# A change to a kernel

A Trainium2 kernel in raw Bass for eight cores. Each change is traced through the code before it is run; then its result is given, and at the end why.

## The inputs

From the reference program:

~~~python
D_MODEL = 1024
BATCH = 8
SEQ = 4096
DEPTH = 2
N_A = DEPTH // 2
N_B = DEPTH - N_A
CONV_WIDTH = 3
N_HEADS = 16
HEAD_DIM = D_MODEL // N_HEADS
D_FF = -(-8 * D_MODEL // (3 * 256)) * 256
Q_BLOCK = 128
N_MOD = 6
LN_EPS = 1e-5
DEEPNORM_ALPHA = (2.0 * DEPTH) ** 0.25
DEEPNORM_BETA = (8.0 * DEPTH) ** -0.25
def setup_inputs(seed: int = 0) -> dict:
    key = jax.random.key(seed)
    ks = jax.random.split(key, 24)
    D, F, H = D_MODEL, D_FF, N_HEADS
    nrm = lambda k, shape, scale: jax.random.normal(k, shape, jnp.float32) * scale
    return {
        "x": nrm(ks[0], (BATCH, SEQ, D), 1.0),
        "c": nrm(ks[1], (BATCH, D), 1.0),
        "w_ada": nrm(ks[2], (DEPTH, D, N_MOD * D), 0.5 * D ** -0.5),
        "b_ada": nrm(ks[3], (DEPTH, N_MOD * D), 0.02),
        "conv_w_in": nrm(ks[4], (N_A, D, 3 * D), D ** -0.5),
        "conv_w": nrm(ks[5], (N_A, CONV_WIDTH, D), CONV_WIDTH ** -0.5),
        "conv_w_out": nrm(ks[6], (N_A, D, D), DEEPNORM_BETA * D ** -0.5),
        "w_ada_kv": nrm(ks[7], (D, 2 * D), 0.5 * D ** -0.5),
        "b_ada_kv": nrm(ks[8], (2 * D,), 0.02),
        "w_k": nrm(ks[9], (D, D), D ** -0.5),
        "w_v": nrm(ks[10], (D, D), DEEPNORM_BETA * D ** -0.5),
        "w_f": nrm(ks[11], (D, H), D ** -0.5),
        "b_f": jax.random.uniform(ks[12], (H,), jnp.float32, 1.0, 5.0),
        "attn_w_q": nrm(ks[13], (N_B, D, D), D ** -0.5),
        "attn_w_o": nrm(ks[14], (N_B, D, D), DEEPNORM_BETA * D ** -0.5),
        "ffn_w_gate": nrm(ks[15], (DEPTH, D, F), D ** -0.5),
        "ffn_w_up": nrm(ks[16], (DEPTH, D, F), D ** -0.5),
        "ffn_w_down": nrm(ks[17], (DEPTH, F, D), DEEPNORM_BETA * F ** -0.5),
        "ln1_g": 1.0 + nrm(ks[18], (DEPTH, D), 0.02),
        "ln1_b": nrm(ks[19], (DEPTH, D), 0.02),
        "ln2_g": 1.0 + nrm(ks[20], (DEPTH, D), 0.02),
        "ln2_b": nrm(ks[21], (DEPTH, D), 0.02),
    }
~~~

## The kernel

This version passes the check below. Parts that the changes do not touch are left out, as marked.

~~~python
import numpy as np
import concourse.bass as bass
import concourse.mybir as mybir
from concourse.bass_utils import run_bass_kernel_spmd
F32 = mybir.dt.float32
BF16 = mybir.dt.bfloat16
AF = mybir.ActivationFunctionType
ALU = mybir.AluOpType
D = 1024
S = 4096
NH = 16
DFF = 2816
NFC = DFF // 128
TT = 512
NT = S // TT
KC = D // 128
# ... lines 17 to 21 left out
    for i, _ in enumerate(front):
# ... lines 23 to 26 left out
    for _ in back:
        pass
def halved(steps):
    for _ in steps:
        yield
        yield
def build():
    nc = bass.Bass("TRN2", target_bir_lowering=False)
    pe, act, dve, pool, sp = nc.tensor, nc.scalar, nc.vector, nc.gpsimd, nc.sync
    sem = nc.alloc_semaphore
    A = nc.alloc_sbuf_tensor
    now = [0]
    def din(name, shape, dt=F32):
        return nc.dram_tensor(name, shape, dt, kind="ExternalInput").ap()
# ... lines 41 to 61 left out
    AXS = [nc.dram_tensor("axs%d" % i, [NT, 128, KC * TT], F32).ap() for i in range(3)]
    HS = [nc.dram_tensor("hs%d" % i, [NT, 128, KC * TT], BF16).ap() for i in range(2)]
    HQd = nc.dram_tensor("hqd", [NT, 128, KC * TT], BF16).ap()
    KSd = nc.dram_tensor("ksd", [NH, 68, S], BF16).ap()
    VSd = nc.dram_tensor("vsd", [NH, 128, S // 128, 128], BF16).ap()
    pair = [nc.alloc_psum_tensor("pair%d" % i, [128, 1024], F32) for i in range(4)]
    banks = [pair[i // 2][:, (i % 2) * 512:(i % 2) * 512 + 512] for i in range(8)]
    ident = A("ident_sb", [128, 128], F32)
    identb = A("identb", [128, 128], BF16)
    onesb = A("onesb", [128, 128], BF16)
# ... lines 72 to 86 left out
    def at(name, kb, shape, dt):
        return nc.alloc_sbuf_tensor_at(name, shape, dt, offset=arena0 + int(kb * 1024))
# ... lines 89 to 96 left out
    def flat(t):
        return t[:, :, :].rearrange("p a b -> p (a b)")
# ... lines 99 to 127 left out
    def rbank(key):
        return banks[place[key] % 6]
# ... lines 130 to 134 left out
    pv_s = sem("pv_s")
    def pv_scale(i, src, s):
        dve.tensor_scalar(out=pvec(i), in0=src, scalar1=s, scalar2=None, op0=ALU.mult).then_inc(pv_s, 1)
        npv[0] += 1
    def pv_one_plus(i, src, s):
        dve.tensor_scalar(out=pvec(i), in0=src, scalar1=1.0, scalar2=s, op0=ALU.add, op1=ALU.mult).then_inc(pv_s, 1)
        npv[0] += 1
    def pv_second_norm(l):
        b = 1 + 5 * l
        pv_one_plus(b + 4, mvec(l, 4), 1.0)
        dve.wait_ge(pv_s, npv[0])
        dve.tensor_tensor(out=pvec(b + 2), in0=lvec(0, l), in1=pvec(b + 4), op=ALU.mult).then_inc(pv_s, 1)
        dve.tensor_tensor(out=pvec(b + 3), in0=lvec(1, l), in1=pvec(b + 4), op=ALU.mult).then_inc(pv_s, 1)
        npv[0] += 2
        dve.wait_ge(pv_s, npv[0])
        dve.tensor_tensor(out=pvec(b + 3), in0=pvec(b + 3), in1=mvec(l, 3), op=ALU.add).then_inc(pv_s, 1)
        npv[0] += 1
    c_a_out = [sem("c_aout%d" % i) for i in range(3)]
    c_h_out = sem("c_hout")
    ada_ev = sem("ada_ev")
# ... lines 155 to 160 stand in the diff
        acc = [at("acc%d" % i, 4 * i, [128, 1024], F32) for i in range(2)]
        stg = [at("mstg%d" % i, 8 + 4 * i, [128, 1024], F32) for i in range(5)]
        Win = at("Win", 28, [128, 4, 3, KC, 256], BF16)
        Wout = at("Wout", 76, [128, 4, KC, 256], BF16)
        XT = at("XT", 92, [128, 4, D], F32)
# ... lines 166 to 171 left out
        AXs = [at("AX%d" % i, (162, 178, 146)[i], [128, KC, TT], F32) for i in range(3)]
        RB = at("RB", 194, [128, KC, TT], BF16)
        RS = at("RS", 202, [128, TT], F32)
# ... lines 175 to 192 left out
        cen = sem("c_cen")
        sq_s = sem("c_sq")
        var_s = sem("c_var")
# ... lines 196 to 582 left out
        pe_prog()
        act_prog()
# ... lines 585 to 591 stand in the diff
               src[:, (n // 2) * 256:(n // 2) * 256 + 256].rearrange("(kc p) n -> p kc n", p=128))
    def load_down(l, n):
        load_w(("dn", l, n), Wd[l][:, 2 * n:2 * n + 2, :],
               w_down[l][n * 256:(n + 1) * 256, :].rearrange("(f p) n -> p f n", p=128))
    ffn_sems = {}
    def fsem(name):
        if name not in ffn_sems:
            ffn_sems[name] = sem("f_" + name)
# ... lines 600 to 613 stand in the diff
        a_ld = fsem("a_ld")
        gate_s = fsem("gate")
        up_s = fsem("up")
        sl_s = fsem("silu")
        g_s = fsem("g")
# ... lines 619 to 624 stand in the diff
        lnr = fsem("lnr")
        nrm = fsem("nrm")
        lno = fsem("lno")
        a_out = fsem("aout")
        oT = fsem("oT")
        os_act = fsem("os_act")
        os_dve = fsem("os_dve")
        o_out = [fsem("oout%d" % i) for i in range(2)]
        ring_in = [fsem("ring_in%d" % i) for i in range(3)]
        ring_acc = fsem("ring_acc")
        half_sum = fsem("half_sum")
        half_ev = fsem("half_ev")
        NPIECE = 0 if final else 128
        def half_cols(h):
            v, half = h // 2, h % 2
            return (96 + 8 * v if v < 2 else 48 + 8 * (v - 2)) + 4 * half
        def half_src(p):
            h, kc = p // 8, p % 8
            v, half = h // 2, h % 2
# ... lines 644 to 670 left out
        def free_fo(t, n):
            if n % 2 == 0:
                pe.wait_ge(os_act, 4 * t + n // 2 + 1)
            else:
                pe.wait_ge(os_dve, 4 * t + n // 2 + 1)
        freed["fg"] = lambda l_, t, f: pe.wait_ge(sl_s, NFC * (NT * l_ + t) + f + 1)
        freed["fu"] = lambda l_, t, f: pe.wait_ge(g_s, NFC * (NT * l_ + t) + f + 1)
# ... lines 678 to 682 left out
        def pe_front(t):
            h = Hs[t % 2]
            pe.wait_ge(h_ld[t % 2], 16 * ((T0 + t) // 2 + 1))
            for f in range(NFC):
                for k in range(2):
# ... lines 688 to 690 left out
                    if t == 0 and final and f == 2 and k == 0:
                        pe.wait_ge(ot_s, NT * NH)
                    pe_wait_bank(key)
                    for kc in range(KC):
                        ins = pe.matmul(rbank(key)[:, :], W1[l][:, f // 2 * 2 + k, kc, (f % 2) * 128:(f % 2) * 128 + 128],
# ... lines 696 to 698 left out
                if hf >= 0:
                    pe_wait_bank(("fa", hf))
                    pe.wait_ge(ring_acc, 8 * hf + 8)
                    for j in range(4):
                        ins = pe.matmul(rbank(("fa", hf))[:, j:j + 1], macc[hf % 2][:, j * 128:(j + 1) * 128], onec[:, :],
                                        start=True, stop=True)
# ... lines 705 to 714 stand in the diff
                                    start=(f == 0), stop=(f == NFC - 1))
                ins.then_inc(yc, 1)
# ... lines 717 to 723 stand in the diff
            pe.matmul(banks[6][:, :], onesb[:, :], h[:, 1, :], start=False, stop=True).then_inc(mean_s, 1)
# ... lines 725 to 735 stand in the diff
            if final:
                for n in range(8):
                    s_, half = n // 2, n % 2
                    if n < 2:
                        pe.wait_ge(lno, 8 * (T0 + t) + 4 + 4 * half)
                    pe_wait_bank(("fo", t, n))
                    for k in range(4):
                        ins = pe.transpose(rbank(("fo", t, n))[:, k * 128:(k + 1) * 128],
                                           AX[:, half * 4 + k, s_ * 128:(s_ + 1) * 128], ident[:, :])
                    ins.then_inc(oT, 1)
                    if half == 1:
                        yield
        def act_front(t):
            for f in range(NFC):
                n = NFC * (T0 + t) + f
                act.wait_ge(gate_s, n + 1)
                if n >= 2:
                    act.wait_ge(g_s, n - 1)
# ... lines 754 to 761 stand in the diff
            act.activation(out=RS[:, :], in_=banks[7][:, :], func=AF.Ln, scale=1.0 / D,
                           bias=epsc[:, 0:1]).then_inc(lnr, 1)
            act.wait_ge(lnr, 2 * (T0 + t) + 1)
            act.activation(out=RS[:, :], in_=RS[:, :], func=AF.Exp, scale=-0.5).then_inc(lnr, 1)
            yield
            yield
            for m in range(KC):
                act.wait_ge(nrm, 8 * (T0 + t) + m + 1)
                act.activation(out=AX[:, m, :], in_=AX[:, m, :], func=AF.Identity,
# ... lines 771 to 774 left out
            yield
            if final:
# ... lines 777 to 785 stand in the diff
            a = macc[h % 2]
            if kc == 0 and h >= 2:
# ... lines 788 to 794 left out
                dve.scalar_tensor_tensor(out=a[:, :], in0=mring[p % 3][:, :], scalar=cact[:, kc:kc + 1], in1=a[:, :],
                                         op0=ALU.mult, op1=ALU.add).then_inc(ring_acc, 1)
# ... lines 797 to 802 stand in the diff
                    dve.wait_ge(yc, 8 * (T0 + t))
                dve.tensor_tensor(out=Gt[:, f, :], in0=rbank(("fu", l, t, f))[:, :], in1=SL[n % 2][:, :],
                                  op=ALU.mult).then_inc(g_s, 1)
                if t >= 1 and NFC * (t - 1) + f < NPIECE:
                    dve_piece(NFC * (t - 1) + f)
                hf = half_at(t, f)
                if hf >= 0:
                    c0 = half_cols(hf)
                    dve.wait_ge(half_sum, hf + 1)
                    dve.tensor_tensor(out=modT[:, c0:c0 + 4], in0=rbank(("fa", hf))[:, 0:4], in1=bT[:, c0:c0 + 4],
                                      op=ALU.add).then_inc(half_ev, 1)
                if not final and t == NT - 1 and f == 0:
# ... lines 815 to 818 left out
                    dve.wait_ge(pv_s, npv[0])
                yield
        def dve_two_terms(src, h, k, a):
            dve.wait_ge(acc_s, a)
            dve.tensor_copy(out=h[:, k, :], in_=src[:, :]).then_inc(acc_s, 1)
            dve.wait_ge(acc_s, a + 1)
            dve.tensor_tensor(out=SQ[:, :], in0=src[:, :], in1=h[:, k, :], op=ALU.subtract).then_inc(acc_s, 1)
# ... lines 826 to 832 stand in the diff
                dve.scalar_tensor_tensor(out=AX[:, m, :], in0=rbank(("fd", l, t, m))[:, :], scalar=gvec[:, m:m + 1],
                                         in1=AX[:, m, :], op0=ALU.mult, op1=ALU.add).then_inc(y_used, 1)
                if m > 0:
                    dve.wait_ge(y_used, 8 * (T0 + t) + m + 1)
                    if m > 1:
                        dve.wait_ge(acc_s, a0 + m - 1)
                    dve.tensor_tensor(out=RS[:, :], in0=AX[:, 0, :] if m == 1 else RS[:, :], in1=AX[:, m, :],
# ... lines 840 to 852 stand in the diff
                dve.tensor_tensor(out=RS[:, :] if m == 0 else SQ[:, :], in0=AX[:, m, :], in1=AX[:, m, :],
                                  op=ALU.mult).then_inc(acc_s, 1)
                if m > 0:
# ... lines 856 to 862 stand in the diff
            for m in range(KC):
                dve.tensor_tensor(out=AX[:, m, :], in0=AX[:, m, :], in1=RS[:, :], op=ALU.mult).then_inc(nrm, 1)
                if m % 2 == 1:
                    yield
            for _ in range(3):
                yield
            if final:
# ... lines 870 to 878 stand in the diff
                sp.wait_ge(var_s, T0 + t - 1)
            sp.dma_start(out=flat(Hs[t % 2]), in_=h_in[t]).then_inc(h_ld[t % 2], 16)
        def store(t):
            sp.wait_ge(lno, 8 * (T0 + t) + 8)
            sp.dma_start(out=ax_dst[t], in_=flat(AX)).then_inc(a_out, 16)
        def pool_prog():
            if not final:
# ... lines 886 to 889 left out
            else:
                for t in range(NT):
                    for n in range(8):
                        s_, half = n // 2, n % 2
# ... lines 894 to 900 stand in the diff
            ends = before[3]()
            next(ends)
            load_h(0)
            if not final:
                sp.dma_start(out=flat(AX), in_=ax_in[0]).then_inc(a_ld, 16)
            next(ends)
            load_h(1)
            if final:
                sp.dma_start(out=flat(AX), in_=ax_in[0]).then_inc(a_ld, 16)
            for t in range(1, NT):
                if t + 1 < NT:
                    load_h(t + 1)
                if not final:
# ... lines 914 to 917 left out
                sp.dma_start(out=flat(AX), in_=ax_in[t]).then_inc(a_ld, 16)
# ... lines 919 to 943 left out
    def stage_kv(before):
# ... lines 945 to 957 left out
        a_ld = [sem("k_ald%d" % i) for i in range(2)]
        hk_act = sem("hk_act")
        hk_dve = sem("hk_dve")
        hq_act = sem("hq_act")
        hq_dve = sem("hq_dve")
        hq_out = [sem("hq_out%d" % i) for i in range(2)]
# ... lines 964 to 967 left out
        fb_out = sem("k_fbout")
        k_s = sem("k_k")
        kev_act = sem("k_kev_act")
        kev_dve = sem("k_kev_dve")
        k_out = [sem("k_kout%d" % i) for i in range(2)]
        v_s = sem("k_v")
        vev_act = sem("k_vev_act")
        vev_dve = sem("k_vev_dve")
        v_out = [sem("k_vout%d" % i) for i in range(3)]
# ... lines 977 to 997 left out
        def pe_tile(c):
            HKV = HKVs[c % 2]
# ... lines 1000 to 1020 left out
            for n in range(8):
                s_, half = n // 2, n % 2
# ... lines 1023 to 1028 left out
        def act_hkv(c):
            AX, HKV = AXs[c % 2], HKVs[c % 2]
# ... lines 1031 to 1074 left out
        def dve_hkv(c):
            AX, HKV = AXs[c % 2], HKVs[c % 2]
# ... lines 1077 to 1111 left out
        def dve_tile(c):
# ... lines 1113 to 1128 left out
            for n in range(1, 8, 2):
# ... lines 1130 to 1135 left out
                else:
                    dve.wait_ge(v_out[v % 3], 16 * (v // 3))
                dve.tensor_copy(out=VST[v % 3][:, 8:16, 0:64],
                                in_=rbank(("kv", c, n))[:, :].rearrange("p (h d) -> p h d", d=64)).then_inc(vev_dve, 1)
        def pool_prog():
            pool.wait_ge(up_done, NFC * NT)
# ... lines 1142 to 1148 left out
            for c in range(NT):
                pool.wait_ge(hq_act, 4 * c + 4)
                pool.wait_ge(hq_dve, 4 * c + 4)
                pool.dma_start(out=HQd[c], in_=flat(HQs[c % 2])).then_inc(hq_out[c % 2], 16)
                pool.wait_ge(fb_s, 5 * c + 5)
                pool.dma_start(out=KSd[:, 64:68, c * TT:(c + 1) * TT], in_=FB4[:, :, :]).then_inc(fb_out, 16)
# ... lines 1155 to 1157 left out
            pool.wait_ge(fb_out, 16 * NT)
            for i in range(2):
                pool.wait_ge(hq_out[i], 16 * (NT // 2))
        def sp_prog():
            ends = before[3]()
            for c in range(2):
                next(ends)
                sp.dma_start(out=flat(AXs[c]), in_=AXS[1][c]).then_inc(a_ld[c], 16)
# ... lines 1166 to 1171 stand in the diff
                    sp.wait_ge(hq_act, 4 * c + 4)
                    sp.wait_ge(hq_dve, 4 * c + 4)
                    sp.dma_start(out=flat(AXs[c % 2]), in_=AXS[1][c + 2]).then_inc(a_ld[c % 2], 16)
                sp.wait_ge(kev_act, 4 * c + 4)
                sp.wait_ge(kev_dve, 4 * c + 4)
                for a in range(2):
                    sp.dma_start(out=KS4[a, :, :, c * TT:(c + 1) * TT],
                                 in_=KTs[c % 2][a * 64:(a + 1) * 64, :, :]).then_inc(k_out[c % 2], 16)
                for s_ in range(4):
                    v = 4 * c + s_
                    sp.wait_ge(vev_act, v + 1)
                    sp.wait_ge(vev_dve, v + 1)
                    sp.dma_start(out=VS4[:, :, v, :], in_=VST[v % 3][:, :, :]).then_inc(v_out[v % 3], 16)
            for i in range(2):
                sp.wait_ge(k_out[i], 32 * (NT // 2))
            for i in range(3):
                sp.wait_ge(v_out[i], 16 * ((4 * NT - i + 2) // 3))
        pool_prog()
        sp_prog()
        def all_tiles(tile):
            for c in range(NT):
                yield from tile(c)
        weave(all_tiles(pe_tile), halved(before[0]()), 1, now)
# ... lines 1195 to 1215 stand in the diff
        q_row = [sem("a_qrow%d" % i) for i in range(2)]
        q_s = sem("a_q")
        q_ev = sem("a_qev")
        s_s = sem("a_s")
        exp_s = sem("a_exp")
        pv_s = sem("a_pv")
# ... lines 1222 to 1228 stand in the diff
        cen = sem("a_cen")
        var_s = sem("a_var")
        lnr = sem("a_lnr")
# ... lines 1232 to 1234 left out
        h_out = sem("a_hout")
        g1 = mvec(1, 2)
        NG = [2 * c + 2 for c in range(NT)]
# ... lines 1238 to 1244 stand in the diff
        def group(c, k):
            if k < 2 * c:
                return [(2 * k, 0, 0), (2 * k + 1, 0, TT)]
            if k == 2 * c:
                return [(4 * c, 0, 0), (4 * c + 1, 128, TT), (4 * c + 3, 384, TT + 384)]
# ... lines 1250 to 1276 stand in the diff
                f = nfront(c)
                for m in range(KC):
                    uses.append((c, at_group(c, f + 8 * m), 10 + m, ("y", c - 1, m), (c, at_group(c, f + 8 * m + 7), 10 + m)))
                uses.append((c, at_group(c, f + 64) + 2, 20, ("mean", c - 1, 0), (c, at_group(c, f + 71) + 2, 20)))
                uses.append((c, at_group(c, f + 72), 21, ("var", c - 1, 0), (c, at_group(c, f + 79), 21)))
        for m in range(KC + 2):
            uses.append((NT, m, 0, (("y", NT - 1, m) if m < KC else (("mean", "var")[m - KC], NT - 1, 0)), (NT, m, 0)))
        uses.sort(key=lambda u: u[0:3])
        last = [((-3, 0, 0), None), ((-2, 0, 0), None)]
        side, used_by = {}, {}
        for u in uses:
# ... lines 1288 to 1291 left out
        def sbank(key):
            return banks[6 + side[key]]
        def pe_wait_bank(key):
# ... lines 1295 to 1299 left out
            elif kind == "tr":
                pe.wait_ge(ot_ev, 8 * c + n + 1)
            elif kind == "y":
                pe.wait_ge(y_used, 8 * c + n + 1)
            elif kind == "mean":
                pe.wait_ge(cen, 16 * c + 16)
            else:
                pe.wait_ge(lnr, 2 * c + 1)
        def pe_front(c):
            pe.wait_ge(hq_ld, 16 * c + 16)
            for pr in range(KC):
                for kc in range(KC):
                    if c > 0:
                        yield from until(at_group(c - 1, 8 * pr + kc))
                    if kc == 0:
                        pe_wait_bank(("q", c, pr))
# ... lines 1316 to 1318 left out
        def pe_back(c):
            OT = OTs[c % 2]
            for m in range(KC):
                for kc in range(KC):
                    yield from until(at_y(c, 8 * m + kc))
                    if m == 0 and kc == 0:
                        pe.wait_ge(ot_ev, 8 * c + 8)
# ... lines 1326 to 1329 left out
                ins.then_inc(wo_s, 1)
            yield from until(at_y(c, 64) + 2)
            for m in range(KC):
                yield from until(at_y(c, 64 + m) + 2)
                if m == 0:
                    pe_wait_bank(("mean", c, 0))
                pe.wait_ge(rb_r, 8 * c + m + 1)
                ins = pe.matmul(sbank(("mean", c, 0))[:, :], onesb[:, :], H4[:, m, :], start=(m == 0), stop=(m == KC - 1))
            ins.then_inc(mean_s, 1)
            for m in range(KC):
                yield from until(at_y(c, 72 + m))
                if m == 0:
                    pe_wait_bank(("var", c, 0))
                pe.wait_ge(cen, 16 * c + 2 * m + 2)
                ins = pe.matmul(sbank(("var", c, 0))[:, :], onesb[:, :], H4[:, m, :], start=(m == 0), stop=(m == KC - 1))
            ins.then_inc(var_s, 1)
        def pe_score(c, h, k, i):
            g = NH * c + h
            if k == 0:
                pe.wait_ge(k_in[g % 3], 16 * (g // 3 + 1))
# ... lines 1350 to 1358 stand in the diff
                if j >= 4 * c:
                    ins = pe.matmul(pairs[i % 2][:, col:col + 128], identb[:, :], maskb[:, :], start=False, stop=True)
            ins.then_inc(s_s, 1)
        def pe_value(c, h, k, i):
            g = NH * c + h
            if k == 0:
                pe.wait_ge(v_in[g % 3], 16 * (g // 3 + 1))
# ... lines 1366 to 1376 stand in the diff
            n = 8 * c + pr
            pe.wait_ge(ot_s, 2 * n + 2)
            pe_wait_bank(("tr", c, pr))
            for b in range(4):
                ins = pe.transpose(sbank(("tr", c, pr)).bitcast(BF16)[:, b * 128:(b + 1) * 128], OK[n % 2][:, b, :],
                                   identb[:, :])
            ins.then_inc(tr_s, 1)
        def pe_prog():
            pe.wait_ge(m_in, 16)
            for _ in pe_front(0):
                pass
# ... lines 1388 to 1400 stand in the diff
                for _ in bg:
                    pass
        def beside(c, back, front):
            if c + 1 < NT:
                yield from front(c + 1)
            if c > 0:
# ... lines 1407 to 1412 stand in the diff
                           func=AF.Exp).then_inc(exp_s, 1)
        def act_front(c):
            yield from ()
        def act_back(c):
            yield from until(at_y(c, 79) + 1)
            act.wait_ge(var_s, c + 1)
            if c > 0:
                act.wait_ge(nrm, 8 * c)
            act.activation(out=RS[:, :], in_=sbank(("var", c, 0))[:, :], func=AF.Ln, scale=1.0 / D,
                           bias=epsc[:, 0:1]).then_inc(lnr, 1)
            act.wait_ge(lnr, 2 * c + 1)
            act.activation(out=RS[:, :], in_=RS[:, :], func=AF.Exp, scale=-0.5).then_inc(lnr, 1)
        def act_prog():
            for c in range(NT):
                bg = beside(c, act_back, act_front)
                n = NH * NG[c]
# ... lines 1429 to 1435 left out
        def dve_head(c, h, i):
            g = NH * c + h
            o = banks[4 + g % 2].rearrange("p (b d) -> p b d", b=4)
            dve.wait_ge(pv_s, i + 1)
            dve.reciprocal(out=RL[g % 2][:, :], in_=o[:, :, 64]).then_inc(rl_s, 1)
            if g >= 4 and h % 2 == 0:
                dve.wait_ge(tr_s, g // 2 - 1)
            dve.wait_ge(rl_s, g + 1)
            d0 = (h % 2) * 64
            dve.tensor_tensor(out=OK[g // 2 % 2][:, :, d0:d0 + 64], in0=o[:, :, 0:64],
                              in1=RL[g % 2][:, :].unsqueeze(2).to_broadcast([128, 4, 64]), op=ALU.mult).then_inc(ot_s, 1)
        def dve_turned(c, pr):
            if pr == 0 and c >= 2:
                dve.wait_ge(wo_s, 8 * (c - 1))
            dve.wait_ge(tr_s, 8 * c + pr + 1)
            dve.tensor_copy(out=OTs[c % 2][:, pr, :],
                            in_=sbank(("tr", c, pr)).bitcast(BF16)[:, 0:TT]).then_inc(ot_ev, 1)
        def dve_front(c):
            QT = QTs[c % 2]
            for pr in range(KC):
                if c > 0:
# ... lines 1457 to 1463 stand in the diff
        def dve_back(c):
            for m in range(KC):
                yield from until(at_y(c, 8 * m + 7))
                if m == 0:
                    dve.wait_ge(a_ld, 16 * c + 16)
                    if c > 0:
                        dve.wait_ge(h_out, 16 * c)
                dve.wait_ge(wo_s, 8 * c + m + 1)
                dve.scalar_tensor_tensor(out=AX[:, m, :], in0=sbank(("y", c, m))[:, :], scalar=g1[:, m:m + 1],
                                         in1=AX[:, m, :], op0=ALU.mult, op1=ALU.add).then_inc(y_used, 1)
# ... lines 1474 to 1480 stand in the diff
                                         in1=AX[:, m, :], op0=ALU.mult, op1=ALU.add).then_inc(cen, 1)
                dve.wait_ge(cen, 16 * c + 2 * m + 1)
# ... lines 1483 to 1489 stand in the diff
                dve.tensor_tensor(out=AX[:, m, :], in0=AX[:, m, :], in1=RS[:, :], op=ALU.mult).then_inc(nrm, 1)
# ... lines 1491 to 1496 stand in the diff
            for _ in dve_front(0):
                pass
# ... lines 1499 to 1510 stand in the diff
                for _ in bg:
                    pass
# ... lines 1513 to 1523 stand in the diff
        def load_hq(c):
            if c > 0:
                pool.wait_ge(q_s, 8 * c)
            pool.dma_start(out=flat(HQ), in_=HQd[c]).then_inc(hq_ld, 16)
        def load_row(c):
            if c < 2:
                pool.wait_ge(q_one, c + 1)
            if c >= 2:
                pool.wait_ge(s_s, base[c - 1])
            pool.dma_start(out=QTs[c % 2][64:65, :, :],
                           in_=KSd[:, 65, c * TT:(c + 1) * TT].rearrange("(o h) t -> o h t", o=1)).then_inc(q_row[c % 2], 16)
        def store(c):
            pool.wait_ge(lno, 8 * c + 8)
# ... lines 1537 to 1575 stand in the diff
            sp.wait_ge(wo_s, 8 * (NT - 1))
            sp.wait_ge(h_out, 16)
            yield
            sp.wait_ge(wo_s, 8 * NT)
# ... lines 1580 to 1590 left out
    ends = stage_ffn(0, AXS[0], HS[0], AXS[1], mvec(0, 5), pvec(11), pvec(12), False, ends)
# ... lines 1592 to 1631 left out
~~~

## The check

Each version is built for the chip and then run in the instruction-level simulator with its race detector on. The run must end, and the outputs must be finite and agree with the reference within bounds. A version can fail by a data race, a semaphore race, a deadlock, NaN or inf, wrong values, a read of memory that it has not written, or a refusal by the build. The simulator fills memory that was never written with NaN and refuses most reads of bytes that still belong to an earlier tile.

## Change 1, to the kernel above

~~~diff
--- before.py
+++ after.py
@@ -155,6 +155,14 @@
     m_in = sem("m_in")
     wf_in = sem("wf_in")
     ot_s = sem("a_ot")
+    wo_s = sem("a_wo")
+    k_in = [sem("kin%d" % i) for i in range(3)]
+    v_in = [sem("vin%d" % i) for i in range(3)]
+    KB0 = [at("KBs%d" % i, 8 + i, [68, TT], BF16) for i in range(3)]
+    VB0 = [at("VBs%d" % i, 11 + i, [128, TT // 128, 128], BF16) for i in range(3)]
+    def load_first_heads(h):
+        sp.dma_start(out=KB0[h % 3][:, :], in_=KSd[h, :, 0:TT]).then_inc(k_in[h % 3], 16)
+        sp.dma_start(out=VB0[h % 3][:, :, :], in_=VSd[h, :, 0:TT // 128, :]).then_inc(v_in[h % 3], 16)
     Wq = at("Wq", 28, [128, KC, D], BF16)
     Wo = at("Wo", 144, [128, KC, D], BF16)
     def stage_conv():
@@ -585,7 +593,7 @@
         dve_prog()
         return pe_tail, act_tail, dve_tail, sp_next
     W1 = [at("f%d_W1" % l, 0, [128, 22, KC, 256], BF16) for l in range(2)]
-    Wd = [at("f%d_Wd" % l, (146, 114)[l], [128, NFC, D], BF16) for l in range(2)]
+    Wd = [at("f%d_Wd" % l, (146, 92)[l], [128, NFC, D], BF16) for l in range(2)]
     def load_gate_up(l, n):
         src = (w_gate, w_up)[n % 2][l]
         load_w(("gu", l, n), W1[l][:, n, :, :],
@@ -600,14 +608,18 @@
         return ffn_sems[name]
     def stage_ffn(l, ax_in, h_in, ax_dst, gvec, aG, aB, final, before):
         T0 = NT * l
+        A0 = [28 * t + l * (28 * NT - 18) for t in range(NT)]
         q = "f%d_" % l
         AX = at(q + "AX", (92, 160)[l], [128, KC, TT], F32)
         Hs = [at(q + "H%d" % i, ((108, 116), (184, 176))[l][i], [128, KC, TT], BF16) for i in range(2)]
-        Gt = at(q + "G", (124, 92)[l], [128, NFC, TT], BF16)
+        Gt = at(q + "G", (124, 136)[l], [128, NFC, TT], BF16)
         SL = [at(q + "SL%d" % i, 88 + 2 * i, [128, TT], F32) for i in range(2)]
         RS = at(q + "RS", (194, 200)[l], [128, TT], F32)
         SQ = at(q + "SQ", (196, 202)[l], [128, TT], F32)
         OS = [at(q + "OS%d" % i, 192 + 2 * i, [128, 512], F32) for i in range(2)] if final else []
+        OL = [at("OL%d" % i, 2 * i, [128, 512], F32) for i in range(8)] if final else []
+        def o_buf(t, n):
+            return OL[n] if t == NT - 1 else OS[n % 2]
         macc = [at("macc%d" % i, 190 + 2 * i, [128, 512], F32) for i in range(2)] if not final else []
         mring = [at("mring%d" % i, 198 + 2 * i, [128, 512], F32) for i in range(3)] if not final else []
         h_ld = [fsem("h_ld%d" % i) for i in range(2)]
@@ -619,6 +631,7 @@
         yc = fsem("yc")
         y_used = fsem("y_used")
         acc_s = fsem("acc")
+        sq_s = fsem("sq")
         mean_s = fsem("mean")
         cen = fsem("cen")
         var_s = fsem("var")
@@ -705,10 +718,11 @@
                     ins.then_inc(half_sum, 1)
                 yield
         def pe_down(t):
-            pe.wait_ge(g_s, NFC * (T0 + t) + NFC)
             for m in range(KC):
                 pe_wait_bank(("fd", l, t, m))
                 for f in range(NFC):
+                    if m == 0 and f in (0, NFC - 2, NFC - 1):
+                        pe.wait_ge(g_s, NFC * (T0 + t) + (f + 1 if f else NFC - 2))
                     if t == 0 and m == 0 and f % 2 == 0:
                         wait_w(pe, ("dn", l, f // 2))
                     ins = pe.matmul(rbank(("fd", l, t, m))[:, :], Wd[l][:, f, m * 128:(m + 1) * 128], Gt[:, f, :],
@@ -717,7 +731,7 @@
         def pe_back(t):
             h = Hs[t % 2]
             yield
-            pe.wait_ge(acc_s, 28 * (T0 + t) + 10)
+            pe.wait_ge(acc_s, A0[t] + 10)
             if t > 0:
                 pe.wait_ge(cen, 8 * (T0 + t))
             pe.matmul(banks[6][:, :], onesb[:, :], h[:, 0, :], start=True, stop=False)
@@ -725,11 +739,17 @@
             yield
             for _ in range(KC + 1):
                 yield
-            pe.wait_ge(acc_s, 28 * (T0 + t) + 28)
             if t > 0:
                 pe.wait_ge(lnr, 2 * (T0 + t))
-            pe.matmul(banks[7][:, :], onesb[:, :], h[:, 2, :], start=True, stop=False)
-            pe.matmul(banks[7][:, :], onesb[:, :], h[:, 3, :], start=False, stop=True).then_inc(var_s, 1)
+            if t < NT - 1:
+                pe.wait_ge(acc_s, A0[t] + 28)
+                pe.matmul(banks[7][:, :], onesb[:, :], h[:, 2, :], start=True, stop=False)
+                pe.matmul(banks[7][:, :], onesb[:, :], h[:, 3, :], start=False, stop=True).then_inc(var_s, 1)
+            else:
+                for m in range(KC):
+                    pe.wait_ge(sq_s, KC * l + m + 1)
+                    ins = pe.matmul(banks[7][:, :], onesb[:, :], h[:, m, :], start=(m == 0), stop=(m == KC - 1))
+                ins.then_inc(var_s, 1)
             yield
             for _ in range(6):
                 yield
@@ -754,8 +774,14 @@
                 act.activation(out=SL[n % 2][:, :], in_=rbank(("fg", l, t, f))[:, :], func=AF.Silu).then_inc(sl_s, 1)
                 yield
         def act_back(t):
-            for _ in range(2 + KC + 1):
-                yield
+            yield
+            yield
+            for m in range(KC):
+                if t == NT - 1:
+                    act.wait_ge(cen, 8 * (T0 + t) + m + 1)
+                    act.activation(out=Hs[t % 2][:, m, :], in_=AX[:, m, :], func=AF.Square).then_inc(sq_s, 1)
+                yield
+            yield
             act.wait_ge(var_s, T0 + t + 1)
             if t > 0:
                 act.wait_ge(nrm, 8 * (T0 + t))
@@ -777,9 +803,9 @@
                 for n in range(0, 8, 2):
                     i = 8 * t + n
                     act.wait_ge(oT, i + 1)
-                    if i >= 2:
+                    if i >= 2 and t < NT - 1:
                         act.wait_ge(o_out[0], 16 * (i // 2))
-                    act.activation(out=OS[0][:, :], in_=rbank(("fo", t, n))[:, :], func=AF.Copy).then_inc(os_act, 1)
+                    act.activation(out=o_buf(t, n)[:, :], in_=rbank(("fo", t, n))[:, :], func=AF.Copy).then_inc(os_act, 1)
                     yield
         def dve_piece(p):
             h, kc = p // 8, p % 8
@@ -797,6 +823,8 @@
         def dve_front(t):
             for f in range(NFC):
                 n = NFC * (T0 + t) + f
+                if final and t == 0 and f == 8:
+                    dve.wait_ge(wo_s, 8 * NT)
                 dve.wait_ge(sl_s, n + 1)
                 dve.wait_ge(up_s, n + 1)
                 if f == 0 and t > 0:
@@ -826,7 +854,7 @@
             dve.wait_ge(acc_s, a + 2)
             dve.tensor_copy(out=h[:, k + 1, :], in_=SQ[:, :]).then_inc(acc_s, 1)
         def dve_down(t):
-            a0 = 28 * (T0 + t)
+            a0 = A0[t]
             dve.wait_ge(a_ld, 16 * (T0 + t + 1))
             for m in range(KC):
                 dve.wait_ge(yc, 8 * (T0 + t) + m + 1)
@@ -840,13 +868,16 @@
                                       op=ALU.add).then_inc(acc_s, 1)
             dve_two_terms(RS, Hs[t % 2], 0, a0 + 7)
         def dve_back(t):
-            a0 = 28 * (T0 + t) + 10
+            a0 = A0[t] + 10
             yield
             yield
             dve.wait_ge(mean_s, T0 + t + 1)
             for m in range(KC):
                 dve.scalar_tensor_tensor(out=AX[:, m, :], in0=banks[6][:, :], scalar=-1.0 / D, in1=AX[:, m, :],
                                          op0=ALU.mult, op1=ALU.add).then_inc(cen, 1)
+                if t == NT - 1:
+                    yield
+                    continue
                 dve.wait_ge(cen, 8 * (T0 + t) + m + 1)
                 if m > 0:
                     dve.wait_ge(acc_s, a0 + 2 * m - 1)
@@ -856,7 +887,8 @@
                     dve.wait_ge(acc_s, a0 + 2 * m)
                     dve.tensor_tensor(out=RS[:, :], in0=RS[:, :], in1=SQ[:, :], op=ALU.add).then_inc(acc_s, 1)
                 yield
-            dve_two_terms(RS, Hs[t % 2], 2, a0 + 15)
+            if t < NT - 1:
+                dve_two_terms(RS, Hs[t % 2], 2, a0 + 15)
             yield
             yield
             dve.wait_ge(lnr, 2 * (T0 + t) + 2)
@@ -870,9 +902,9 @@
                 for n in range(1, 8, 2):
                     i = 8 * t + n
                     dve.wait_ge(oT, i + 1)
-                    if i >= 2:
+                    if i >= 2 and t < NT - 1:
                         dve.wait_ge(o_out[1], 16 * (i // 2))
-                    dve.tensor_copy(out=OS[1][:, :], in_=rbank(("fo", t, n))[:, :]).then_inc(os_dve, 1)
+                    dve.tensor_copy(out=o_buf(t, n)[:, :], in_=rbank(("fo", t, n))[:, :]).then_inc(os_dve, 1)
                     yield
         def load_h(t):
             if t >= 2:
@@ -894,7 +926,7 @@
                         r0 = t * TT + s_ * 128
                         pool.wait_ge((os_act, os_dve)[half], 4 * t + n // 2 + 1)
                         pool.dma_start(out=out[r0:r0 + 128, half * 512:(half + 1) * 512],
-                                       in_=OS[half][:, :]).then_inc(o_out[half], 16)
+                                       in_=o_buf(t, n)[:, :]).then_inc(o_out[half], 16)
                 pool.wait_ge(o_out[0], 16 * 4 * NT)
                 pool.wait_ge(o_out[1], 16 * 4 * NT)
         def sp_prog():
@@ -1166,6 +1198,17 @@
             for c in range(NT):
                 if c == 2:
                     next(ends)
+                if c == NT - 1:
+                    sp.wait_ge(hk_act, 4 * c + 4)
+                    sp.wait_ge(hk_dve, 4 * c - 4)
+                    sp.wait_ge(hq_act, 4 * c)
+                    sp.wait_ge(hq_dve, 4 * c)
+                    sp.wait_ge(k_out[0], 32)
+                    sp.wait_ge(fb_out, 16)
+                    for i in range(3):
+                        sp.wait_ge(v_out[i], (32, 16, 16)[i])
+                    for h in range(3):
+                        load_first_heads(h)
                 if c + 2 < NT:
                     sp.wait_ge(hk_act, 4 * c + 8)
                     sp.wait_ge(hk_dve, 4 * c)
@@ -1195,21 +1238,20 @@
         act_hkv(0)
         weave(all_tiles(act_tile), halved(before[1]()), 1, now)
         weave(all_tiles(dve_tile), halved(before[2]()), 1, now)
-        return k_s, v_s, v_out, fb_out
-    def stage_attn(k_done, v_done, v_stored, f_stored):
+        return v_s, v_out, fb_out, k_out, hq_out, hk_act, hk_dve, vev_act, vev_dve
+    def stage_attn(v_done, v_stored, f_stored, k_stored, hq_stored, hk_act, hk_dve, vev_act, vev_dve):
+        ax_stored = fsem("aout")
         AX = at("AXa", 160, [128, KC, TT], F32)
-        HQ = at("HQ", 44, [128, KC, TT], BF16)
-        QTs = [at("QT%d" % i, (52, 116)[i], [68, NH, TT], BF16) for i in range(2)]
+        HQ = at("HQ", 0, [128, KC, TT], BF16)
+        QTs = [at("QT%d" % i, (92, 116)[i], [68, NH, TT], BF16) for i in range(2)]
         OTs = [at("OT%d" % i, (184, 176)[i], [128, KC, TT], BF16) for i in range(2)]
         H4 = at("H4", 192, [128, KC, TT], BF16)
         KB = [at("KB%d" % i, 84 - 8 * i, [68, S], BF16) for i in range(3)]
-        VB = [at("VB%d" % i, 92 + 8 * i, [128, S // 128, 128], BF16) for i in range(3)]
+        VB = [at("VB%d" % i, (52, 60, 108)[i], [128, S // 128, 128], BF16) for i in range(3)]
         PT = [at("PT%d" % i, 132 + 2 * i, [128, 2 * TT], BF16) for i in range(4)]
         OK = [at("OK%d" % i, 140 + i, [128, 4, 128], BF16) for i in range(2)]
         RL = [at("RL%d" % i, 142 + i, [128, 4], F32) for i in range(2)]
         RS = at("RSa", 200, [128, TT], F32)
-        k_in = [sem("kin%d" % i) for i in range(3)]
-        v_in = [sem("vin%d" % i) for i in range(3)]
         a_ld = sem("a_ald")
         hq_ld = sem("a_hqld")
         q_one = sem("a_qone")
@@ -1222,7 +1264,6 @@
         rl_s = sem("a_rl")
         tr_s = sem("a_tr")
         ot_ev = sem("a_otev")
-        wo_s = sem("a_wo")
         y_used = sem("a_y")
         rb_r = sem("a_rb")
         mean_s = sem("a_mean")
@@ -1238,7 +1279,9 @@
         base = [0]
         for c in range(NT):
             base.append(base[-1] + NH * NG[c])
-        CEN_GAP, END_GAP = 14, 10
+        CEN_GAP = [14, 14] + [20] * (NT - 2)
+        END_GAP = [10, 10] + [24] * (NT - 2)
+        STEP = [1, 1] + [2] * (NT - 2)
         def until(p):
             while now[0] < p:
                 yield
@@ -1250,27 +1293,36 @@
             return [(4 * c + 2, 256, 0)]
         def width(c, k):
             return 2 * TT if k <= 2 * c else 256
-        def ends_head(c, i):
-            return (i - base[c]) % NG[c] == NG[c] - 1
+        VALUE, TURN = 2, 5
+        def locate(i):
+            c = max(k for k in range(NT) if base[k] <= i)
+            return c, (i - base[c]) // NG[c], (i - base[c]) % NG[c]
+        def ends_head(i):
+            c, h, k = locate(i)
+            return k == NG[c] - 1
+        def ends_pair(i):
+            return ends_head(i) and locate(i)[1] % 2 == 1
         def nfront(c):
             return 64 if c + 1 < NT else 0
         def at_group(c, k):
             n = NH * NG[c]
             if c == 0:
                 return 1 + k * (n - 4) // 64
-            p = 1 + k * (n - CEN_GAP - END_GAP) // (nfront(c) + 80)
-            return p + (CEN_GAP if k >= nfront(c) + 72 else 0)
+            p0 = 1 if nfront(c) else 8
+            p = p0 + k * (n - p0 - CEN_GAP[c] - END_GAP[c]) // (nfront(c) + 80)
+            return p + (CEN_GAP[c] if k >= nfront(c) + 72 else 0)
         def at_y(c, k):
             if c + 1 < NT:
                 return at_group(c + 1, nfront(c + 1) + k)
-            return 2 + k // 8 if k < 64 else 9 if k < 72 else 16
+            return 1 + k // 8 if k < 64 else 9 if k < 72 else 16
         pairs = [pair[0], pair[1]]
-        def tr_group(c, pr):
-            return (2 * pr + 2) * NG[c] - 1 + 4
         uses = [(-1, 0, pr, ("q", 0, pr), (-1, 0, pr)) for pr in range(KC)]
         for c in range(NT):
             for pr in range(KC):
-                uses.append((c, tr_group(c, pr), -1, ("tr", c, pr), (c, tr_group(c, pr), -1)))
+                i = base[c] + (2 * pr + 2) * NG[c] - 1 + TURN
+                tc = min(i, base[NT] - 1)
+                tc = max(k for k in range(NT) if base[k] <= tc)
+                uses.append((tc, i - base[tc], -1, ("tr", c, pr), (tc, i - base[tc], -1)))
                 if c + 1 < NT:
                     uses.append((c, at_group(c, 8 * pr), pr, ("q", c + 1, pr), (c, at_group(c, 8 * pr + 7), pr)))
             if c > 0:
@@ -1350,9 +1402,12 @@
                 pe.wait_ge(q_ev, 16 * c + h + 1)
                 if h == 0:
                     pe.wait_ge(q_row[c % 2], 16 * (c // 2 + 1))
+            if i == 0:
+                pe.wait_ge(vev_act, 4 * NT)
+                pe.wait_ge(vev_dve, 4 * NT)
             if i >= 2:
                 pe.wait_ge(exp_s, i - 1)
-            kb = KB[g % 3]
+            kb = (KB if c else KB0)[g % 3]
             for j, q0, col in group(c, k):
                 ins = pe.matmul(pairs[i % 2][:, col:col + TT - q0], kb[0:68, j * 128:(j + 1) * 128],
                                 QTs[c % 2][0:68, h, q0:TT], start=True, stop=(j < 4 * c))
@@ -1366,11 +1421,11 @@
                 if g >= 2:
                     pe.wait_ge(ot_s, g - 1)
             pe.wait_ge(exp_s, i + 1)
-            o = banks[4 + g % 2]
+            o, vb = banks[4 + g % 2], (VB if c else VB0)[g % 3]
             for j, q0, col in group(c, k):
                 for b in range(q0 // 128, 4):
                     p0 = col + b * 128 - q0
-                    ins = pe.matmul(o[:, b * 128:b * 128 + 65], PT[i % 4][:, p0:p0 + 128], VB[g % 3][:, j, 0:65],
+                    ins = pe.matmul(o[:, b * 128:b * 128 + 65], PT[i % 4][:, p0:p0 + 128], vb[:, j, 0:65],
                                     start=(j == 0 and b == 0), stop=(j == 4 * c + b), skip_group_check=True)
             ins.then_inc(pv_s, 1)
         def pe_turn(c, pr):
@@ -1388,13 +1443,14 @@
             for c in range(NT):
                 bg = beside(c, pe_back, pe_front)
                 n = NH * NG[c]
-                for p in range(n + 4):
+                for p in range(n if c + 1 < NT else n + TURN):
+                    i = base[c] + p
                     if p < n:
-                        pe_score(c, p // NG[c], p % NG[c], base[c] + p)
-                    if 2 <= p < n + 2:
-                        pe_value(c, (p - 2) // NG[c], (p - 2) % NG[c], base[c] + p - 2)
-                    if p >= 4 and ends_head(c, base[c] + p - 4) and (p - 4) // NG[c] % 2 == 1:
-                        pe_turn(c, (p - 4) // NG[c] // 2)
+                        pe_score(*locate(i), i)
+                    if 0 <= i - VALUE < base[NT]:
+                        pe_value(*locate(i - VALUE), i - VALUE)
+                    if i >= TURN and ends_pair(i - TURN):
+                        pe_turn(locate(i - TURN)[0], locate(i - TURN)[1] // 2)
                     now[0] = p
                     next(bg, None)
                 now[0] = 10000
@@ -1407,6 +1463,9 @@
                 yield from back(c - 1)
         def act_exp(c, h, k, i):
             act.wait_ge(s_s, i + 1)
+            if i == 0:
+                act.wait_ge(v_stored[2], 16 * ((4 * NT) // 3))
+                act.wait_ge(k_stored[1], 32 * (NT // 2))
             if i >= 4:
                 act.wait_ge(pv_s, i - 3)
             act.activation(out=PT[i % 4][:, 0:width(c, k)], in_=pairs[i % 2][:, 0:width(c, k)],
@@ -1457,7 +1516,7 @@
                     yield from until(at_group(c - 1, 8 * pr + 7))
                 dve.wait_ge(q_s, 8 * c + pr + 1)
                 if pr == 0 and c < 2:
-                    dve.wait_ge((v_done, q_one)[c], (8 * NT, 2)[c])
+                    dve.wait_ge((ax_stored, q_one)[c], (16 * NT, 2)[c])
                 for a in range(2):
                     dve.tensor_scalar(out=QT[0:64, 2 * pr + a, :], in0=sbank(("q", c, pr))[a * 64:(a + 1) * 64, :],
                                       scalar1=0.125, scalar2=None, op0=ALU.mult).then_inc(q_ev, 1)
@@ -1474,7 +1533,7 @@
                 dve.wait_ge(y_used, 8 * c + m + 1)
                 dve.tensor_copy(out=H4[:, m, :], in_=AX[:, m, :]).then_inc(rb_r, 1)
             for m in range(KC):
-                yield from until(at_y(c, 71) + 2 + (m if c + 1 < NT else m // 2))
+                yield from until(at_y(c, 71) + 2 + (m * STEP[c + 1] if c + 1 < NT else m // 2))
                 if m == 0:
                     dve.wait_ge(mean_s, c + 1)
                 dve.scalar_tensor_tensor(out=AX[:, m, :], in0=sbank(("mean", c, 0))[:, :], scalar=-1.0 / D,
@@ -1483,7 +1542,7 @@
                 dve.tensor_tensor(out=H4[:, m, :], in0=AX[:, m, :], in1=AX[:, m, :], op=ALU.mult).then_inc(cen, 1)
             hA, hB, aG, aB = pvec(8), pvec(9), pvec(6), pvec(7)
             for m in range(KC):
-                yield from until(at_y(c, 79) + (4 + m if c + 1 < NT else 3 + m // 2))
+                yield from until(at_y(c, 79) + (4 + m * STEP[c + 1] if c + 1 < NT else 3 + m // 2))
                 if m == 0:
                     dve.wait_ge(lnr, 2 * c + 2)
                 n = 8 * c + m
@@ -1491,6 +1550,8 @@
                 dve.wait_ge(nrm, n + 1)
                 dve.tensor_scalar(out=H4[:, m, :], in0=AX[:, m, :], scalar1=hA[:, m:m + 1], scalar2=hB[:, m:m + 1],
                                   op0=ALU.mult, op1=ALU.add)
+                if c + 1 < NT:
+                    yield from until(at_y(c, 79) + 3 + (m + 1) * STEP[c + 1])
                 dve.tensor_scalar(out=AX[:, m, :], in0=AX[:, m, :], scalar1=aG[:, m:m + 1], scalar2=aB[:, m:m + 1],
                                   op0=ALU.mult, op1=ALU.add).then_inc(lno, 1)
         def dve_prog():
@@ -1499,12 +1560,12 @@
             for c in range(NT):
                 bg = beside(c, dve_back, dve_front)
                 n = NH * NG[c]
-                for p in range(n + 4):
+                for p in range(n if c + 1 < NT else n + TURN):
                     i = base[c] + p
-                    if 2 <= p < n + 2 and ends_head(c, i - 2):
-                        dve_head(c, (p - 2) // NG[c], i - 2)
-                    if p >= 4 and ends_head(c, i - 4) and (p - 4) // NG[c] % 2 == 1:
-                        dve_turned(c, (p - 4) // NG[c] // 2)
+                    if 0 <= i - VALUE < base[NT] and ends_head(i - VALUE):
+                        dve_head(*locate(i - VALUE)[0:2], i - VALUE)
+                    if i >= TURN and ends_pair(i - TURN):
+                        dve_turned(locate(i - TURN)[0], locate(i - TURN)[1] // 2)
                     now[0] = p
                     next(bg, None)
                 now[0] = 10000
@@ -1513,11 +1574,14 @@
         def sp_prog():
             sp.wait_ge(f_stored, 16 * NT)
             sp.wait_ge(v_done, 8 * NT)
-            for g in range(NT * NH):
+            sp.wait_ge(hq_stored[1], 16 * (NT // 2))
+            for g in range(3, NT * NH):
                 c, h = g // NH, g % NH
-                if g >= 3:
-                    b = g - 3
-                    sp.wait_ge(pv_s, base[b // NH] + (b % NH + 1) * NG[b // NH])
+                b = g - 3
+                sp.wait_ge(pv_s, base[b // NH] + (b % NH + 1) * NG[b // NH])
+                if c == 0:
+                    load_first_heads(h)
+                    continue
                 n = (c + 1) * TT
                 sp.dma_start(out=KB[g % 3][:, 0:n], in_=KSd[h, :, 0:n]).then_inc(k_in[g % 3], 16)
                 sp.dma_start(out=VB[g % 3][:, 0:n // 128, :], in_=VSd[h, :, 0:n // 128, :]).then_inc(v_in[g % 3], 16)
@@ -1537,39 +1601,37 @@
             pool.dma_start(out=AXS[2][c], in_=flat(AX)).then_inc(a_out, 16)
             pool.dma_start(out=HS[1][c], in_=flat(H4)).then_inc(h_out, 16)
         def pool_prog():
-            pool.wait_ge(k_done, 8 * NT)
+            pool.wait_ge(hk_act, 4 * NT + 4)
+            pool.wait_ge(hk_dve, 4 * NT - 4)
             load_hq(0)
-            pool.wait_ge(v_done, 8 * NT)
+            pool.wait_ge(ax_stored, 16 * NT)
             pool.memset(QTs[0][64:68, :, :], 1.0).then_inc(q_one, 1)
             load_row(0)
+            pool.dma_start(out=flat(AX), in_=AXS[1][0]).then_inc(a_ld, 16)
+            load_hq(1)
             for i in range(3):
                 pool.wait_ge(v_stored[i], 16 * ((4 * NT - i + 2) // 3))
             pool.memset(QTs[1][64:68, :, :], 1.0).then_inc(q_one, 1)
-            pool.dma_start(out=flat(AX), in_=AXS[1][0]).then_inc(a_ld, 16)
-            load_hq(1)
             for c in range(NT):
                 if c + 1 < NT:
                     load_row(c + 1)
                 if c + 2 < NT:
                     load_hq(c + 2)
                 if c == NT - 1:
-                    for n in range(17):
-                        if n == 7:
-                            pool.wait_ge(q_s, 8 * NT)
-                        if n == 13:
-                            pool.wait_ge(s_s, base[NT - 1])
+                    pool.wait_ge(q_s, 8 * NT)
+                    for n in range(13):
                         load_gate_up(1, n)
+                    pool.wait_ge(s_s, base[NT - 1])
+                    for n in range(4):
+                        load_down(1, n)
                 if c > 0:
                     store(c - 1)
                     pool.wait_ge(a_out, 16 * c)
                     pool.dma_start(out=flat(AX), in_=AXS[1][c]).then_inc(a_ld, 16)
             pool.wait_ge(pv_s, base[NT])
-            for n in range(17, 22):
+            for n in range(13, 22):
                 load_gate_up(1, n)
-            pool.wait_ge(ot_ev, NT * KC)
-            for n in range(11):
-                if n == 7:
-                    pool.wait_ge(wo_s, 8 * NT)
+            for n in range(4, 11):
                 load_down(1, n)
             store(NT - 1)
         def sp_next():
~~~

### Trace

1. Hunks in order.
- Head of build: `wo_s`, `k_in`, `v_in` move up. New KB0 (8-11 KiB) and VB0 (11-14 KiB).
- FFN: Wd of l=1 moves to 92, G to 136. `A0`, `OL`, `o_buf`, `sq_s` are new.
- `pe_down` splits its `g_s` wait. The last tile's variance comes from ScalarE squares in Hs.
- `dve_front` waits on `wo_s` at f=8.
- The last output tile uses eight OL buffers.
- K/V stage: SP loads the first three heads at c=7.
- Attention: HQ, QT[0] and VB move. CEN_GAP, END_GAP, STEP, VALUE and TURN are new. The group loop crosses tiles, so `uses`, PE and DVE loops change.
- Start waits and the order of pool loads change.

2. First heads. Does DRAM hold the data? `k_out[0]` at 32 covers tile 0's two K stores and `fb_out` at 16 its extra rows. `v_out` at (32,16,16) covers v=0,3 then 1 then 2, exactly blocks 0..3. Bytes 8-14: the waits `hk_act` 32 and `hk_dve` 24 mean tile 6 is normalized, since the existing load wait `4*c+8` / `4*c` gives 8 ScalarE steps for tile 0 and 4+4 afterwards. `hq_act`/`hq_dve` 28 cover its second use. The owner of 8-14 in that stage is declared in left-out lines; the waits fit AXs[0].

3. K/V loads later: g=3 waits `pv_s` for head 0, then `load_first_heads(3)` brings k_in[0] to 32, and PE waits 16*(3//3+1)=32. At g=16 the buffer changes to KB[1] and VB[1], count 16*6=96; six loads on slot 1 (1,4,7,10,13,16) give 96. This closes.

4. Space in attention (KiB): HQ 0-8, KB0/VB0 8-14, Wq 28-44, VB 52-68 and 108-116, KB 68-92, QT[0] 92-108, QT[1] 116-132, PT 132-140, OK and RL to 144, Wo 144-160. No overlap. QT[0] replaces FFN 0's AX (92-108), whose stores are counted by `aout`; 16*8=128 is waited for. Other K/V tenants are in left-out lines.

5. FFN counters. `acc_s` for l=0 ends at 28*7+10=206; A0 for l=1 starts at 28*8-18=206. `sq_s` runs 1..8, then 9..16, as `KC*l+m+1` asks. RS on the last tile is not written by DVE in `dve_back`, and ScalarE's Ln follows `var_s`. ScalarE squares into Hs after `cen`, which follows `mean_s`, so the mean operands are no longer needed. Closed.

6. `pe_down` waits 20 before f=0, 21 at f=20, 22 at f=21: each G chunk is covered. Wd l=1 chunks 0..3 occupy 92-108 = QT[0], last read by c=6 scores; `s_s >= base[7]` covers it. Chunks 4..10 (108-136) follow all `pv_s`. G f=8 starts at 144 = Wo, guarded by `wo_s` 64. OL (0-16) replaces early W1 chunks after the last front.

7. Two side banks (6, 7) serve "q", "y", "mean", "var" and "tr". The turns now come at (2*pr+2)*NG-1+5. Tile c=2: NG=6, n=96, so turns fall at 4 (tile 1's last), 16, 28, 40, 52, 64, 76, 88.

8. Background of tile 2: p0=1, CEN_GAP=20, END_GAP=24, so at_group(2,k)=1+k*(96-1-20-24)//144=1+51k//144 below k=136. For tile 1's tail: y4 35..37, y5 at k=104..111: 37..40; y6 at 112..119: 40..43; y7 at 120..127: 43..45. Mean starts at k=128: 46+2=48, and ends at k=135: 48+2=50. Var starts at 49+20=69.

9. Which bank does each get? The choosing lines 1288-1291 are left out, but `last` keeps an end per bank, starting at (-3..) and (-2..), so the bank whose last use ended earlier is the natural reading. With y4 on A and y5 on B: the turn at 40 takes A, y6 takes A (end (40,-1) against (40,15)), y7 takes B, mean takes A, the turn at 52 takes B (45 against 50), and the turn at 64 takes A (50 against 52), the mean's bank. Strict alternation over the same sequence also puts the turn at 64 on the mean's bank.

10. Is that bank free by then? `pe_wait_bank` for a mean predecessor runs `pe.wait_ge(cen, 16 * c + 16)`; with c=1 that is 32. DVE centers at `until(at_y(c, 71) + 2 + (m * STEP[c + 1] ...))`: at_y(1,71)=at_group(2,135)=48, STEP[2]=2, so m=7 comes at 48+2+14=64. After m=6 `cen` stands at 16+14=30.

11. Order inside DVE's p=64: `if i >= TURN and ends_pair(i - TURN): dve_turned(...)` comes before `now[0] = p` and `next(bg, None)`. Group 64-5=59 ends head 9, so `dve_turned(2,4)` is issued and does `dve.wait_ge(tr_s, 21)`. That count comes from PE's fifth turn of tile 2. PE's turn waits `cen` 32. The instructions that raise `cen` from 30 to 32 are m=7's, in the background, behind that very DVE wait. The Trainium skill's PSUM page gives VectorE a strict FIFO, so it cannot pass.

12. Can the background run earlier? `until` yields while `now[0] < 64`, and `now[0]` becomes 64 only after `dve_turned`. No. The old numbers escaped: at_group(2,135)=68, last centering at 77, turns at 75 (y7's bank) and 87 (mean's bank, after 77).

13. Neighbouring tiles: tile 1 has E=40, centering done at 47, turns 44 (other bank) and 52: clear. Tile 3: at_group=78, mean ends 80, centering done 94, turns 84 and 100: clear. Only tile 2 has the coincidence.

14. Forecast: the buffer moves and counters close as far as printed lines go. The first fault met is the cycle in tile 2 at p=64: PE's turn waits for `cen` 32, DVE waits for `tr_s` 21 ahead of the centering that would give it. It holds on every schedule, given the bank choice that `last` suggests. A hang is expected.

Verdict before the run: it deadlocks (chance of passing: 24 in 100).

### Result

The version deadlocked.

~~~text
DeadlockException: Deadlock detected!
simulate(): machine quiescent with 5 timeline(s) still parked — deadlock:
  Core 0: PE waits for DVE, DVE waits for PE.
  Core 0: PE is stuck at I-18474 (EventSemaphore, just before kernel.py:1436): a_cen (Sem224) is 30 and must be >= 32. DVE I-35623 (TensorScalarPtr, kernel.py:1539) would add 1, but comes 2 instructions after I-35621, where DVE is stuck; 97 more instructions would add to it.
  Core 0: DVE is stuck at I-35621 (EventSemaphore, just before kernel.py:1510): a_tr (Sem219) is 20 and must be >= 21. PE I-18478 (Matmult, kernel.py:1436) would add 1, but comes 4 instructions after I-18474, where PE is stuck; 43 more instructions would add to it.
  Core 0: ACT is stuck at I-32145 (EventSemaphore, just before kernel.py:1471): a_s (Sem215) is 161 and must be >= 162. PE I-18481 (Matmult, kernel.py:1415) would add 1, but comes 7 instructions after I-18474, where PE is stuck; 990 more instructions would add to it.
  Core 0: PL is stuck at I-15364 (EventSemaphore, just before kernel.py:1601): a_lno (Sem228) is 8 and must be >= 16. DVE I-35641 (TensorScalarPtr, kernel.py:1555) would add 1, but comes 20 instructions after I-35621, where DVE is stuck; 55 more instructions would add to it.
  Core 0: SP is stuck at I-15609 (EventSemaphore, just before kernel.py:1586): a_pv (Sem217) is 159 and must be >= 162. PE I-18490 (Matmult, kernel.py:1428) would add 1, but comes 16 instructions after I-18474, where PE is stuck; 992 more instructions would add to it.
~~~

## Trying a fix

Steps 8 to 12 found this: PE's `a_cen` 30 against 32 is the mean-bank wait at p=64, `a_tr` 20 against 21 is `dve_turned(2,4)`, and the missing increment is the m=7 centering paced by `STEP[2]`. The repair must place that centering before p=64 in tile 2.

~~~diff
--- before.py
+++ after.py
@@ -1282,5 +1282,5 @@
         CEN_GAP = [14, 14] + [20] * (NT - 2)
         END_GAP = [10, 10] + [24] * (NT - 2)
-        STEP = [1, 1] + [2] * (NT - 2)
+        STEP = [1, 1, 1] + [2] * (NT - 3)
         def until(p):
             while now[0] < p:
~~~

Tile 2 now centers at p=50 to 57, before the turn at 64 and the variance products from 69; normalization ends at 82 of 96. No count or buffer moves. Later tiles keep a step of 2; with the earlier-ended bank chosen, their turns inside the centering span take the other bank. The risk is a second fault in the moved buffers or the last FFN tile, which this run never reached. Chance of passing: 77 in 100.

The patched version passed the check.

The run confirms that tile 2 gets past the turn at 64, and the whole program passes; it was not run on a chip. The patch cures the hang by centering at 50 to 57, giving up the two-step spacing in tile 2, for the normalization too. The try's "must place that centering before p=64" is too strict: giving the turn at 64 the other bank would also break the cycle. `uses` still closes the mean at `at_group(c, f + 71) + 2`, short of the last centering. Recording the real end there is the way to let the planner see it. That later turns take the other bank is a guess at left-out lines.

## Why change 1 failed

The deciding rule is that a queue cannot pass its own wait, so the last consumer of a bank must be issued ahead of any wait in its own queue that needs the bank's next user. It comes from the Trainium skill's PSUM page, strict FIFO for VectorE, and from the message. Before the change the turn at 75 also fell inside the centering, but on the other bank. By the same rule a chip should hang too; that was not run.

The trace in hindsight. The forecast was right, by the real cause. Steps 7 to 11 decide it, and their numbers recount.

Step 12 is false in "87 (mean's bank, after 77)": in the old schedule the variance, at 83, takes the mean's bank, so the turn at 87 gets the other one. Step 13 is false in "E=40, centering done at 47": at_group(1, 135) = 1+5265//144 = 37, so the mean ends at 39 and centering at 46; its "clear" stands. Its closing "Only tile 2" stands, but it left tiles 4 to 7 unchecked: a turn falls inside the centering there too (in tile 4 at 124, the step of the last centering), but by step 9's reading it gets the other bank. The patched version keeps those turns and steps, and it passed.

Step 1 is false in calling `CEN_GAP` and `END_GAP` new: they were the scalars 14 and 10, and the change made them lists per tile.

Step 9 rested on the left-out bank choice, step 2 on left-out owners of bytes 8 to 14. The first result settles step 9's shared bank at the turn of 64.

To carry over. When a schedule change stretches the steps that consume a PSUM bank, recompute the interval that the bank planner records for it against the last consumer's step, and check which wait precedes that consumer on its in-order queue.
